# A change to a kernel

A Trainium2 kernel in Tile for eight cores. Each change is traced through the code before it is run; then its result is given, and at the end why.

## The inputs

From the reference program:

~~~python
D_MODEL = 1024
BATCH = 1
SEQ = 512
DEPTH = 2
N_MIXERS = 2
ATTN_PAIRS = ((128, 1), (512, 4), (2048, 16))
N_ATTN_GROUPS = len(ATTN_PAIRS)
HEADS_PER_GROUP = 8
HEAD_DIM = D_MODEL // HEADS_PER_GROUP
ATTN_WIDTH = HEADS_PER_GROUP * HEAD_DIM
QKV_WIDTH = N_ATTN_GROUPS * 3 * ATTN_WIDTH
N_ALIBI_HEADS = N_ATTN_GROUPS * HEADS_PER_GROUP
Q_BLOCK = 128
POOL_WINDOWS = (2, 4, 8, 16)
POOL_GROUPS = len(POOL_WINDOWS)
POOL_GROUP_DIM = D_MODEL // POOL_GROUPS
D_FF = ((8 * D_MODEL + 3 * 256 - 1) // (3 * 256)) * 256
N_ATTN_LAYERS = (DEPTH + 1) // 2
N_POOL_LAYERS = DEPTH // 2
RMS_EPS = 1e-6
kernel_name = "dilated_attn_pool_hybrid_trunk"
_drawn_inputs = setup_float32
def setup_float32(seed: int = 0) -> dict:
    key = jax.random.key(0)
    ks = jax.random.split(key, 13)
    f32 = jnp.float32
    nA, nP = N_ATTN_LAYERS, N_POOL_LAYERS
    return {
        "x": jax.random.normal(ks[0], (BATCH, SEQ, D_MODEL), f32),
        "attn_norm": 1.0 + 0.02 * jax.random.normal(ks[1], (nA, D_MODEL), f32),
        "w_qkv": jax.random.normal(ks[2], (nA, D_MODEL, QKV_WIDTH), f32) * D_MODEL ** -0.5,
        "w_attn_out": jax.random.normal(ks[3], (nA, ATTN_WIDTH, D_MODEL), f32) * ATTN_WIDTH ** -0.5,
        "pool_norm": 1.0 + 0.02 * jax.random.normal(ks[4], (nP, D_MODEL), f32),
        "w_pool_in": jax.random.normal(ks[5], (nP, D_MODEL, D_MODEL), f32) * D_MODEL ** -0.5,
        "w_pool_group": jax.random.normal(ks[6], (nP, POOL_GROUPS, POOL_GROUP_DIM, POOL_GROUP_DIM), f32) * POOL_GROUP_DIM ** -0.5,
        "pool_scale": 0.5 + 0.1 * jax.random.normal(ks[7], (nP, D_MODEL), f32),
        "ffn_norm": 1.0 + 0.02 * jax.random.normal(ks[8], (DEPTH, D_MODEL), f32),
        "w_ffn_gate_up": jax.random.normal(ks[9], (DEPTH, D_MODEL, 2 * D_FF), f32) * D_MODEL ** -0.5,
        "w_ffn_down": jax.random.normal(ks[10], (DEPTH, D_FF, D_MODEL), f32) * D_FF ** -0.5,
        "final_norm": 1.0 + 0.02 * jax.random.normal(ks[11], (D_MODEL,), f32),
    }
def setup_float32(seed=0):
    import zlib
    import numpy as np
    out = dict(_drawn_inputs(seed))
    spreads = {}
    factors = {'attn_norm': 4.712, 'pool_norm': 7.691, 'ffn_norm': 2.917, 'final_norm': 2.83}
    for name, (base, spread) in spreads.items():
        noise = np.random.default_rng([zlib.crc32(name.encode()), seed]).standard_normal(out[name].shape)
        drawn = base * np.exp(spread * noise) if base else spread * noise
        out[name] = __import__('jax').numpy.asarray(drawn.astype(out[name].dtype))
    for name, factor in factors.items():
        out[name] = (out[name] * factor).astype(out[name].dtype)
    return out
def setup_inputs():
    return {k: jnp.asarray(v).astype(jnp.bfloat16) for k, v in setup_float32(0).items()}
~~~

## The kernel

This version passes the check below.

~~~python
import numpy as np
import ml_dtypes
import concourse.bass as bass
import concourse.tile as tile
from concourse import mybir
BF = mybir.dt.bfloat16
F32 = mybir.dt.float32
F32R = mybir.dt.float32r
ALU = mybir.AluOpType
ACTF = mybir.ActivationFunctionType
AX = mybir.AxisListType
GROUP = [list(range(8))]
CORES = ("core_a", "core_b", "hbm")
EPS = 1e-6
ENG = mybir.EngineType
NEG = -1.0e30
def input_shard_spec():
    return {
        "w_attn_out": (None, None, CORES),
        "w_ffn_down": (None, None, CORES),
        "ffn_norm": (None, CORES),
        "pool_norm": (None, CORES),
        "pool_scale": (None, CORES),
    }
def _token_order():
    s = np.arange(128)
    return 4 * (s % 32) + s // 32
def _tables():
    bf = ml_dtypes.bfloat16
    tok = _token_order()
    c_bf = np.eye(128, dtype=np.float32).astype(bf)
    slopes = np.exp2(-8.0 * np.arange(1, 25, dtype=np.float32) / 24).reshape(3, 8)
    sl = np.zeros((8, 128, 3), np.float32)
    for h in range(8):
        sl[h, :, :] = slopes[:, h][None, :]
    q = tok
    dist = np.full((128, 2, 4, 128), NEG, np.float32)
    for v in range(2):
        d = 128 + q[:, None] - q[None, :]
        dist[:, v, 1] = np.where(d <= 128, -d, NEG)
        d = q[:, None] - q[None, :]
        dist[:, v, 2] = np.where(d >= 0, -d, NEG)
        for slot, n in ((0, 2 + v), (3, v)):
            i = 32 * n + q // 4
            j = np.arange(64)
            dd = i[:, None] - j[None, :]
            dist[:, v, slot, 0:64] = np.where(dd >= 0, -4.0 * dd, NEG)
            same = (i[:, None] - j[None, :]) % 4 == 0
            dist[:, v, slot, 64:128] = np.where((dd >= 0) & same, -4.0 * dd, NEG)
    dist = dist.reshape(128, 1024).astype(bf)
    band = np.zeros((8, 128, 3, 128), np.float32)
    for core in range(8):
        w = (2, 4, 8, 16)[core // 2]
        for kind in range(3):
            off = 128 if kind == 2 else 0
            lag = off + q[None, :] - q[:, None]
            cnt = np.minimum(q + 1, w) if kind == 0 else np.full(128, w)
            mat = ((lag >= 0) & (lag < w)) / cnt[None, :].astype(np.float32)
            mat = mat - (lag == 0)
            band[core, :, kind, :] = mat
    band = band.astype(bf)
    sel = np.zeros((128, 260), np.float32)
    p = np.arange(128)
    for n in range(2):
        sel[:, 128 * n : 128 * n + 128] = (p[:, None] % 32 == p[None, :] % 32) & ((p[None, :] % 64) // 32 == n)
    sel[:, 256:260] = p[:, None] // 32 == np.arange(4)[None, :]
    return c_bf, sl, dist, band, sel
def kernel(tc, ins, outs):
    from contextlib import ExitStack
    nc = tc.nc
    pid = nc.partition_id()
    c_bf_np, sl_np, dist_np, band_np, sel_np = _tables()
    t_bf = nc.inline_tensor(c_bf_np, name="t_bf")
    t_sl = nc.inline_tensor(sl_np, name="t_sl")
    t_dist = nc.inline_tensor(dist_np, name="t_dist")
    t_sel = nc.inline_tensor(sel_np, name="t_sel")
    t_band = nc.inline_tensor(band_np, name="t_band")
    x_d = ins["x"][0]
    out_d = outs[0][0]
    wq_d = ins["w_qkv"][0].rearrange("(k p) (b c) -> p k b c", p=128, b=9)
    wo_d = ins["w_attn_out"][0].rearrange("(k p) c -> p k c", p=128)
    wpi_d = ins["w_pool_in"][0].rearrange("(k p) c -> p k c", p=128)
    wpg_d = ins["w_pool_group"][0].rearrange("g (k p) c -> p g k c", p=128)
    wgu_d = [ins["w_ffn_gate_up"][l].rearrange("(k p) (u c) -> p k u c", p=128, u=2) for l in range(2)]
    wd_d = [ins["w_ffn_down"][l].rearrange("(r i) c -> i r c", r=8) for l in range(2)]
    J_ROWS = (128, 128, 96)
    with ExitStack() as ctx:
        sb = ctx.enter_context(tc.sbuf_pool(name="sb", bufs=1))
        wk = ctx.enter_context(tc.sbuf_pool(name="wk", bufs=2))
        ps = ctx.enter_context(tc.psum_pool(name="ps", bufs=1))
        def bank(shape, dtype=F32, name="mm"):
            return ps.tile(shape, dtype, name=name, tag="mm", bufs=8)
        ident_b = sb.tile([128, 128], BF, name="ident_b")
        ident_f = sb.tile([128, 128], F32, name="ident_f")
        ones_r = sb.tile([128, 128], F32R, name="ones_r")
        ones_b = sb.tile([128, 256], BF, name="ones_b")
        sel = sb.tile([128, 260], F32, name="sel")
        slp = sb.tile([128, 3], F32, name="slp")
        dist = sb.tile([128, 2, 4, 128], BF, name="dist", tag="XD")
        bias = sb.tile([128, 2, 4, 128], F32, name="bias")
        band = sb.tile([128, 3, 128], BF, name="band")
        g_rows = sb.tile([8, 128], BF, name="g_rows")
        g_attn_f = sb.tile([128, 8], F32, name="g_attn_f")
        gv_b = sb.tile([128, 4], BF, name="gv_b")
        gv = sb.tile([128, 5], F32, name="gv")
        gfin = sb.tile([128, 128], BF, name="gfin")
        expo = sb.tile([128, 8], F32, name="expo")
        x_nat = [sb.tile([128, 1024], BF, name=f"x_nat{n}", tag=f"X{n}" if n else "weffx") for n in range(4)]
        x_own = sb.tile([128, 4, 128], BF, name="x_own")
        wf = {
            b: sb.tile([128, 8, 128], F32R, name=f"wf{b}", tag=f"W{2 * (b // 3) + b % 3}") for b in (0, 1, 3, 4, 6, 7)
        }
        wv = [sb.tile([128, 8, 128], BF, name=f"wv{g}") for g in range(3)]
        wo = sb.tile([128, 8, 128], BF, name="wo")
        wgu = [[[sb.tile([128, 4, 352], BF, name=f"wgu{l}{u}{a}", tag=f"W{2 * u + a}" if l else f"G{2 * u + a}") for a in range(2)] for u in range(2)] for l in range(2)]
        wd = [[sb.tile([128, 8, 128], BF, name=f"wd{l}{j}", tag=(f"W{4 + j}" if j < 2 else "D3") if l else f"D{j}") for j in range(3)] for l in range(2)]
        wpi = [sb.tile([128, 4, 256], BF, name=f"wpi{a}", tag="XD" if a else "X1") for a in range(2)]
        wpg = sb.tile([128, 2, 128], BF, name="wpg")
        xT = [sb.tile([128, 8, 256], BF, name=f"xT{h}") for h in range(2)]
        xTf = [sb.tile([128, 8, 256], F32R, name=f"xTf{h}") for h in range(2)]
        o_own = [sb.tile([128, 256], BF, name=f"o_own{h}") for h in range(2)]
        o_all = [sb.tile([128, 8, 256], BF, name=f"o_all{h}") for h in range(2)]
        res = [sb.tile([128, 512], F32, name=f"res{s}") for s in range(3)]
        resg = [sb.tile([128, 512], F32, name=f"resg{s}", tag="resg") for s in range(2)]
        xg = [[sb.tile([128, 256], BF, name=f"xg{s}{h}", tag=f"xg{s % 2}{h}") for h in range(2)] for s in range(3)]
        xa = [[sb.tile([128, 8, 256], BF, name=f"xa{s}{h}") for h in range(2)] for s in range(2)]
        xa.append(xa[0])
        ssc = [[sb.tile([128, 2], F32, name=f"ssc{s}{h}") for h in range(2)] for s in range(3)]
        ssa = [[sb.tile([128, 8, 2], F32, name=f"ssa{s}{h}") for h in range(2)] for s in range(3)]
        hT = [[[sb.tile([128, 256], BF, name=f"hT{l}{h}{j}", tag=f"hT{h}{j}") for j in range(3)] for h in range(2)] for l in range(2)]
        hA = [[[sb.tile([128, 8, 256], BF, name=f"hA{h}{j}") for j in range(3)] for h in range(2)]]
        hA.append(hA[0])
        fin = [sb.tile([128, 72], F32, name=f"fin{n}") for n in range(4)]
        fina = [sb.tile([128, 8, 72], F32, name=f"fina{n}") for n in range(4)]
        shared = [t[:] for t in o_all]
        for h in range(2):
            shared += [xa[s][h][:] for s in range(2)] + [ssa[s][h][:] for s in range(3)]
            shared += [hA[0][h][j][:] for j in range(3)]
        shared += [t[:] for t in fina]
        n_sems = 2 + 6 + 6 + 12 + 4
        cc = ctx.enter_context(tc.collective(replica_groups=GROUP, shared_outs=shared, sems=n_sems))
        ctx.enter_context(tc.manual_schedule(engines={ENG.PE, ENG.Activation, ENG.DVE, ENG.Pool, ENG.SP}))
        sem_it = iter(cc.sems)
        def gather(dst, src):
            sem = next(sem_it)
            inc = cc.remote_dma_broadcast_einops(dst, src, remote_sem=sem, repeat="R p f -> S p R f")
            cc.wait_inc(sem, inc, acquire=[dst])
        sent = {}
        st = {}
        def load_x(n):
            nc.sync.dma_start(
                out=x_nat[n][:], in_=x_d[128 * n : 128 * n + 128, :].rearrange("(i c) d -> c i d", c=4)
            )
        def load_wq(b):
            src = wq_d[:, :, b, bass.ds(pid * 128, 128)]
            if b % 3 == 2:
                nc.sync.dma_start(out=wv[b // 3][:], in_=src)
            else:
                st[b] = wk.tile([128, 8, 128], BF, name="wst", tag="y", bufs=4)
                nc.sync.dma_start(out=st[b][:], in_=src)
        def conv(b, eng=None, lo=0, hi=8):
            (eng or nc.gpsimd).tensor_copy(wf[b][:, lo:hi, :], st[b][:, lo:hi, :])
        def load_after(load, inst):
            tc.add_manual_dep(
                load.ins, inst.ins.name,
                mybir.DependencyInfo(mybir.DependencyClass.Sync, mybir.DependencyReason.DATA),
                reason="keeps the exchange ahead of the load",
            )
        def load_gu(l, u, a):
            return nc.sync.dma_start(
                out=wgu[l][u][a][:], in_=wgu_d[l][:, 4 * a : 4 * a + 4, u, bass.ds(pid * 352, 352)]
            )
        def load_down(l, j):
            rows = J_ROWS[j]
            return nc.sync.dma_start(out=wd[l][j][0:rows], in_=wd_d[l][128 * j : 128 * j + rows])
        load_x(0)
        load_x(1)
        nc.scalar.dma_start(out=ident_b[:], in_=t_bf[:, :])
        nc.scalar.dma_start(out=g_rows[:], in_=ins["attn_norm"][0].rearrange("(k p) -> k p", p=128))
        load_wq(0)
        load_wq(1)
        load_x(2)
        load_x(3)
        load_wq(3)
        load_wq(4)
        nc.vector.memset(ones_b[:], 1.0)
        nc.vector.tensor_copy(ones_r[:], ones_b[:, 0:128])
        nc.gpsimd.memset(expo[:], -0.5)
        nc.scalar.preload_act_table(ACTF.Exp)
        def warm(n):
            w = bank([128, 256])
            for _ in range(n):
                nc.tensor.matmul(w[:], lhsT=ones_b[:, 0:128], rhs=ones_b[:], start=True, stop=True)
        def rstd_cols(dst, sumsq, cols):
            t = wk.tile([128, 8], F32, name="rs_t")
            nc.vector.tensor_scalar(t[:, 0:cols], sumsq, 1.0 / 1024, EPS, ALU.mult, ALU.add)
            nc.gpsimd.tensor_tensor(dst, t[:, 0:cols], expo[:, 0:cols], ALU.pow)
        def rows_diag(rcol):
            dg = wk.tile([128, 2, 128], F32R, name="dg")
            for n in range(2):
                nc.vector.tensor_scalar(dg[:, n], ident_f[:], rcol[:, n : n + 1], None, ALU.mult)
            return dg
        def rows_mm(dst, dg):
            pr = bank([128, 256])
            nc.tensor.matmul(pr[:], lhsT=ones_r[:], rhs=dg[:].rearrange("p n t -> p (n t)"), start=True, stop=True)
            nc.scalar.copy(dst, pr[:])
        ss0 = sb.tile([128, 4], F32, name="ss0")
        r0 = sb.tile([128, 4], F32, name="r0")
        rb0 = [sb.tile([128, 256], F32, name=f"rb0{h}") for h in range(2)]
        rv12 = [sb.tile([128, 4], F32, name=f"rv12{h}") for h in range(2)]
        def x_square(n):
            junk = xT[n // 2][:, 4 * (n % 2) : 4 * (n % 2) + 4, :].rearrange("p k t -> p (k t)")
            nc.scalar.activation(junk, x_nat[n][:], ACTF.Square, accum_out=ss0[:, n : n + 1])
        def x_transpose(n, k_act):
            h, lo = n // 2, 128 * (n % 2)
            pt = bank([128, 8, 128], BF)
            for k in range(8):
                nc.tensor.transpose(pt[:, k, :], x_nat[n][:, 128 * k : 128 * k + 128], ident_b[:])
            nc.vector.tensor_tensor(
                xTf[h][:, 0:k_act, lo : lo + 128], pt[:, 0:k_act, :],
                g_attn_f[:, 0:k_act].unsqueeze(2).to_broadcast([128, k_act, 128]), ALU.mult,
            )
            for k in range(k_act, 8):
                nc.scalar.activation(xTf[h][:, k, lo : lo + 128], pt[:, k, :], ACTF.Copy, scale=g_attn_f[:, k : k + 1])
        def x_rstd(h):
            rstd_cols(r0[:, 2 * h : 2 * h + 2], ss0[:, 2 * h : 2 * h + 2], 2)
        def x_cast(h):
            nc.scalar.copy(xT[h][:], xTf[h][:].bitcast(F32))
        def v_masks(h):
            mk = wk.tile([128, 2, 4], F32, name="mk")
            for n in range(2):
                nc.vector.tensor_scalar(mk[:, n], sel[:, 256:260], r0[:, 2 * h + n : 2 * h + n + 1], None, ALU.mult)
            return mk
        def v_scales(h, mk):
            pv = bank([128, 4])
            for n in range(2):
                nc.tensor.matmul(pv[:], lhsT=sel[:, 128 * n : 128 * n + 128], rhs=mk[:, n], start=(n == 0), stop=(n == 1))
            nc.vector.tensor_copy(rv12[h][:], pv[:])
        qT = [[sb.tile([128, 256], F32R if g == 0 else F32, name=f"qT{g}{h}") for h in range(2)] for g in range(3)]
        kT = [[sb.tile([128, 256], F32R if g == 0 else F32, name=f"kT{g}{h}") for h in range(2)] for g in range(3)]
        v0 = [sb.tile([128, 2, 128], BF, name=f"v0{h}") for h in range(2)]
        v12 = [sb.tile([128, 4, 128], BF, name=f"v12{h}") for h in range(2)]
        def qk_mm(g, j, h):
            acc = bank([128, 256])
            w = wf[3 * g + j]
            for k in range(8):
                nc.tensor.matmul(acc[:], lhsT=w[:, k, :], rhs=xTf[h][:, k, :], start=(k == 0), stop=(k == 7))
            return acc
        def qk_evac(g, j, h, acc):
            if j == 0:
                nc.vector.scalar_tensor_tensor(qT[g][h][:], acc[:], 128.0 ** -0.5, rb0[h][:], ALU.mult, ALU.mult)
            else:
                nc.vector.tensor_tensor(kT[g][h][:], acc[:], rb0[h][:], ALU.mult)
        def qk(g, h):
            for j in range(2):
                qk_evac(g, j, h, qk_mm(g, j, h))
        def v_first(h):
            acc = bank([128, 2, 128])
            for n in range(2):
                for k in range(8):
                    nc.tensor.matmul(
                        acc[:, n, :], lhsT=xT[h][:, k, 128 * n : 128 * n + 128], rhs=wv[0][:, k, :],
                        start=(k == 0), stop=(k == 7),
                    )
            for n in range(2):
                nc.scalar.activation(v0[h][:, n, :], acc[:, n, :], ACTF.Copy, scale=r0[:, 2 * h + n : 2 * h + n + 1])
        def v_rest(h):
            acc = bank([128, 4, 128])
            for c in range(4):
                for k in range(8):
                    for g in (1, 2):
                        for n in range(2):
                            at = 64 * (g - 1) + 32 * n
                            nc.tensor.matmul(
                                acc[at : at + 32, c, :], lhsT=xT[h][:, k, 128 * n + 32 * c : 128 * n + 32 * c + 32],
                                rhs=wv[g][:, k, :], start=(k == 0), stop=(k == 7), tile_position=(0, at),
                            )
            nc.vector.tensor_tensor(
                v12[h][:], acc[:], rv12[h][:].unsqueeze(2).to_broadcast([128, 4, 128]), ALU.mult
            )
        def s_mm(n):
            h, lo = n // 2, 128 * (n % 2)
            first = {0: 2, 1: 1, 2: 0, 3: 0}[n]
            s = bank([128, 4, 128])
            q0 = qT[0][h][:, lo : lo + 128]
            if first <= 1:
                m = n - 1
                nc.tensor.matmul(
                    s[:, 1, :], lhsT=q0, rhs=kT[0][m // 2][:, 128 * (m % 2) : 128 * (m % 2) + 128], start=True, stop=True
                )
            nc.tensor.matmul(s[:, 2, :], lhsT=q0, rhs=kT[0][h][:, lo : lo + 128], start=True, stop=True)
            for slot, kh in ((3, h), (0, 0)):
                if slot == 0 and first > 0:
                    continue
                for g in (1, 2):
                    for c in range(4):
                        keys = kT[g][kh][:].rearrange("p (n c i) -> p n c i", n=2, c=4)[:, :, c, :]
                        nc.tensor.matmul(
                            s[32 * c : 32 * c + 32, slot, 64 * (g - 1) : 64 * g],
                            lhsT=qT[g][h][:, lo + 32 * c : lo + 32 * c + 32], rhs=keys, start=True, stop=True,
                            tile_position=(0, 32 * c),
                        )
            return s, slice(first, 4)
        def s_exp(n, s, sl):
            sneg = wk.tile([128, 4, 128], F32, name="sneg", tag="y", bufs=4)
            nmax = wk.tile([128, 1], F32, name="nmax")
            den = wk.tile([128, 1], F32, name="den")
            prob = wk.tile([128, 4, 128], BF, name="prob")
            nc.vector.tensor_tensor(sneg[:, sl, :], s[:, sl, :], bias[:, n % 2, sl, :], ALU.add)
            nc.vector.tensor_reduce(nmax[:], sneg[:, sl, :], AX.XY, ALU.max, negate=True)
            nc.scalar.activation(prob[:, sl, :], sneg[:, sl, :], ACTF.Exp, bias=nmax[:], accum_out=den[:])
            return prob, den, sl
        def s_norm(prob, den, sl):
            nc.vector.reciprocal(den[:], den[:])
            nc.vector.tensor_scalar(prob[:, sl, :], prob[:, sl, :], den[:], None, ALU.mult)
        def p_transpose(prob, den, sl):
            pt = bank([128, 4, 128], BF)
            pT = wk.tile([128, 4, 128], BF, name="pT")
            for t in range(sl.start, 4):
                nc.tensor.transpose(pt[:, t, :], prob[:, t, :], ident_b[:])
            nc.scalar.copy(pT[:, sl, :], pt[:, sl, :])
            return pT
        def pv_mm(n, o, pT, first):
            h, lo = n // 2, 128 * (n % 2)
            ops = [(o[:, lo : lo + 128], v0[h][:, n % 2, :], pT[:, 2, :])]
            if first <= 1:
                ops.append((o[:, lo : lo + 128], v0[(n - 1) // 2][:, (n - 1) % 2, :], pT[:, 1, :]))
            for slot, kh in ((3, h), (0, 0)):
                if slot == 0 and first > 0:
                    continue
                for c in range(4):
                    at = lo + 32 * c
                    ops.append((o[:, at : at + 32], v12[kh][:, c, :], pT[:, slot, 32 * c : 32 * c + 32]))
            for i, (dst, l, r) in enumerate(ops):
                nc.tensor.matmul(dst, lhsT=l, rhs=r, start=(i == 0), stop=(i == len(ops) - 1), skip_group_check=True)
        rcol = [[sb.tile([128, 2], F32, name=f"rcol{s}{h}") for h in range(2)] for s in range(3)]
        rrow = {
            (s, h): sb.tile([128, 256], F32, name=f"rrow{s}{h}", tag=f"rrow{h}") for s in (0, 2) for h in range(2)
        }
        def publish(s, h, acc):
            hs = slice(256 * h, 256 * h + 256)
            x_new = res[s][:, hs]
            if s == 0:
                xg_inst = nc.vector.tensor_scalar(xg[s][h][:], acc[:], gv[:, 0:1], None, ALU.mult)
            else:
                scale = gv[:, 1:2] if s == 1 else gv[:, 4:5]
                xg_inst = nc.vector.scalar_tensor_tensor(xg[s][h][:], acc[:], scale, resg[s - 1][:, hs], ALU.mult, ALU.add)
            sent[s, h] = xg_inst
            gather(xa[s][h][:], xg[s][h][:])
            if s == 0:
                nc.vector.tensor_copy(x_new, acc[:])
            elif s == 1:
                nc.vector.tensor_tensor(x_new, acc[:], res[0][:, hs], ALU.add)
            else:
                nc.vector.scalar_tensor_tensor(x_new, acc[:], gv[:, 3:4], res[1][:, hs], ALU.mult, ALU.add)
            sq = wk.tile([128, 256], BF, name="sq")
            nc.scalar.activation(sq[:], x_new, ACTF.Square)
            if s < 2:
                nc.scalar.activation(resg[s][:, hs], x_new, ACTF.Copy, scale=gv[:, s + 1 : s + 2])
            return sq
        def send_ss(s, h, sq):
            pc = bank([128, 2])
            for n in range(2):
                nc.tensor.matmul(pc[:, n : n + 1], lhsT=sq[:, 128 * n : 128 * n + 128], rhs=ones_b[:, 0:1], start=True, stop=True)
            nc.vector.tensor_copy(ssc[s][h][:], pc[:])
            gather(ssa[s][h][:], ssc[s][h][:])
        def stats(s, h):
            tot = wk.tile([128, 2], F32, name="tot")
            nc.vector.tensor_reduce(tot[:], ssa[s][h][:].rearrange("p r n -> p n r"), AX.X, ALU.add)
            rstd_cols(rcol[s][h][:], tot[:], 2)
        def w_out(h):
            acc = bank([128, 256])
            for n in range(2):
                nc.tensor.matmul(
                    acc[:, 128 * n : 128 * n + 128], lhsT=x_own[:, 2 * h + n, :], rhs=ident_b[:],
                    start=(n == 0), stop=False, skip_group_check=True,
                )
            for k in range(8):
                nc.tensor.matmul(acc[:], lhsT=wo[:, k, :], rhs=o_all[h][:, k, :], start=False, stop=(k == 7), skip_group_check=True)
            return acc
        def gu_mm(l, h, u, j):
            rows = J_ROWS[j]
            cs = slice(128 * j, 128 * j + rows)
            p = bank([128, 256])
            for k in range(8):
                nc.tensor.matmul(p[0:rows], lhsT=wgu[l][u][k // 4][:, k % 4, cs], rhs=xa[2 * l][h][:, k, :], start=(k == 0), stop=(k == 7))
            return p
        def gu_evac(l, h, j, pg, pu):
            rows = J_ROWS[j]
            r = rrow[2 * l, h]
            gn = wk.tile([128, 256], F32, name="gn")
            sg = wk.tile([128, 256], F32, name="sg")
            nc.vector.tensor_tensor(gn[0:rows], pg[0:rows], r[0:rows], ALU.mult)
            nc.scalar.activation(sg[0:rows], gn[0:rows], ACTF.Silu)
            nc.vector.tensor_tensor(sg[0:rows], sg[0:rows], r[0:rows], ALU.mult)
            sent[l, h, j] = nc.vector.tensor_tensor(hT[l][h][j][0:rows], pu[0:rows], sg[0:rows], ALU.mult)
            gather(hA[l][h][j][0:rows], hT[l][h][j][0:rows])
        def gate_up(l, h, mid, tail):
            pend = None
            for j in range(3):
                pg = gu_mm(l, h, 0, j)
                for f in mid.get(j, ()):
                    f()
                if pend:
                    gu_evac(l, h, *pend)
                pu = gu_mm(l, h, 1, j)
                pend = (j, pg, pu)
                if j > 0 or 1 not in mid:
                    gu_evac(l, h, *pend)
                    pend = None
                for f in tail.get(j, ()):
                    f()
        def down(l, h, between=()):
            acc = bank([128, 256])
            i = 0
            for j in range(3):
                rows = J_ROWS[j]
                for k in range(8):
                    nc.tensor.matmul(acc[:], lhsT=wd[l][j][0:rows, k, :], rhs=hA[l][h][j][0:rows, k, :], start=(i == 0), stop=(i == 23))
                    i += 1
                if j == 0:
                    for f in between:
                        f()
            return acc
        weff = sb.tile([128, 8, 128], BF, name="weff", tag="weffx")
        wpT = [sb.tile([128, 1024], BF, name=f"wpT{c}", tag=f"X{2 + c}") for c in range(2)]
        def fold_transpose(c):
            pt = bank([128, 8, 128], BF)
            for k in range(8):
                nc.tensor.transpose(pt[:, k, :], wpi[k // 4][:, k % 4, 128 * c : 128 * c + 128], ident_b[:])
            nc.scalar.copy(wpT[c][:].rearrange("p (k m) -> p k m", k=8), pt[:])
        def fold_mm(a):
            acc = bank([128, 4, 128])
            for k in range(4):
                for c in range(2):
                    kk = 4 * a + k
                    nc.tensor.matmul(acc[:, k, :], lhsT=wpT[c][:, 128 * kk : 128 * kk + 128], rhs=wpg[:, c, :], start=(c == 0), stop=(c == 1))
            nc.vector.tensor_copy(weff[:, 4 * a : 4 * a + 4, :], acc[:])
        vp = [sb.tile([128, 128], BF, name=f"vp{n}") for n in range(4)]
        def pool_in(h):
            accs = []
            for n in range(2):
                acc = bank([128, 128])
                for k in range(8):
                    nc.tensor.matmul(acc[:], lhsT=xa[1][h][:, k, 128 * n : 128 * n + 128], rhs=weff[:, k, :], start=(k == 0), stop=(k == 7))
                accs.append(acc)
            return accs
        def pool_band(h, accs):
            nc.vector.tensor_scalar(vp[2 * h][:], accs[0][:], rcol[1][h][:, 0:1], None, ALU.mult)
            nc.scalar.activation(vp[2 * h + 1][:], accs[1][:], ACTF.Copy, scale=rcol[1][h][:, 1:2])
            acc = bank([128, 256])
            for n in (2 * h, 2 * h + 1):
                lo = 128 * (n % 2)
                nc.tensor.matmul(acc[:, lo : lo + 128], lhsT=vp[n][:], rhs=band[:, 0 if n == 0 else 1, :], start=True, stop=(n == 0))
                if n > 0:
                    nc.tensor.matmul(acc[:, lo : lo + 128], lhsT=vp[n - 1][:], rhs=band[:, 2, :], start=False, stop=True)
            return acc
        def down_last(n):
            h, lo = n // 2, 128 * (n % 2)
            acc = bank([128, 128])
            nc.tensor.matmul(acc[:], lhsT=res[2][:, 128 * n : 128 * n + 128], rhs=ident_f[:], start=True, stop=False)
            i = 0
            for j in range(3):
                rows = J_ROWS[j]
                for k in range(8):
                    nc.tensor.matmul(acc[:], lhsT=hA[1][h][j][0:rows, k, lo : lo + 128], rhs=wd[1][j][0:rows, k, :], start=False, stop=(i == 23))
                    i += 1
            junk = wk.tile([128, 128], BF, name="junk2")
            nc.scalar.activation(junk[:], acc[:], ACTF.Square, accum_out=fin[n][:, 64:65])
            nc.vector.tensor_tensor(fin[n][:, 0:64].bitcast(BF), acc[:], gfin[:], ALU.mult)
            gather(fina[n][:, :, 0:65], fin[n][:, 0:65])
        def finish(n):
            tot = wk.tile([128, 1], F32, name="ftot")
            rf = wk.tile([128, 1], F32, name="frs")
            nc.vector.tensor_reduce(tot[:], fina[n][:, :, 64], AX.X, ALU.add)
            rstd_cols(rf[:], tot[:], 1)
            y = wk.tile([128, 8, 128], BF, name="y", tag="y", bufs=4)
            nc.vector.tensor_scalar(y[:], fina[n][:, :, 0:64].bitcast(BF), rf[:], None, ALU.mult)
            rows = out_d[128 * n : 128 * n + 128, :].rearrange("(i c) d -> c i d", c=4)
            nc.sync.dma_start(out=rows, in_=y[:].rearrange("p r f -> p (r f)"))
        grp = pid // 2
        load_wq(6)
        load_wq(7)
        nc.sync.dma_start(out=sel[:], in_=t_sel[:, :])
        nc.sync.dma_start(out=slp[:], in_=t_sl[bass.ds(pid, 1), :, :].squeeze(0))
        nc.sync.dma_start(out=dist[:].rearrange("p a b c -> p (a b c)"), in_=t_dist[:, :])
        load_wq(2)
        load_wq(5)
        load_wq(8)
        nc.sync.dma_start(out=wo[:], in_=wo_d)
        for n in range(4):
            nc.sync.dma_start(
                out=x_own[:, n, :],
                in_=x_d[128 * n : 128 * n + 128, bass.ds(pid * 128, 128)].rearrange("(i c) d -> c i d", c=4),
            )
        for i, nm in enumerate((("ffn_norm", 0), ("pool_norm", 0), ("ffn_norm", 1), ("pool_scale", 0))):
            nc.sync.dma_start(out=gv_b[:, i : i + 1], in_=ins[nm[0]][nm[1]].rearrange("(p o) -> p o", o=1))
        for a in range(2):
            for u in range(2):
                load_gu(0, u, a)
        load_down(0, 0)
        warm(16)
        pg8 = bank([128, 8], BF)
        nc.tensor.transpose(pg8[:], g_rows[:], ident_b[0:8, 0:8])
        nc.vector.tensor_copy(g_attn_f[:], pg8[:])
        nc.vector.tensor_copy(ident_f[:], ident_b[:])
        x_square(0)
        x_square(1)
        x_transpose(0, 5)
        x_rstd(0)
        conv(0, nc.vector, 0, 4)
        conv(0, None, 4, 8)
        x_transpose(1, 5)
        dg = rows_diag(r0[:, 0:2])
        warm(6)
        a0 = qk_mm(0, 0, 0)
        conv(1)
        x_transpose(2, 5)
        a1 = qk_mm(0, 1, 0)
        x_transpose(3, 5)
        rows_mm(rb0[0][:], dg)
        qk_evac(0, 0, 0, a0)
        qk_evac(0, 1, 0, a1)
        x_square(2)
        x_square(3)
        conv(3)
        b0 = qk_mm(0, 0, 1)
        conv(4)
        b1 = qk_mm(0, 1, 1)
        x_rstd(1)
        dg = rows_diag(r0[:, 2:4])
        qk(1, 0)
        x_cast(0)
        conv(6)
        conv(7)
        b2 = qk_mm(1, 0, 1)
        rows_mm(rb0[1][:], dg)
        b3 = qk_mm(1, 1, 1)
        qk_evac(0, 0, 1, b0)
        qk_evac(0, 1, 1, b1)
        qk_evac(1, 0, 1, b2)
        mk = [v_masks(h) for h in range(2)]
        nc.vector.tensor_scalar(bias[:, :, 1:3, :], dist[:, :, 1:3, :], slp[:, 0:1], None, ALU.mult)
        for v in range(2):
            nc.gpsimd.tensor_scalar(bias[:, v, 0:4:3, 0:64], dist[:, v, 0:4:3, 0:64], slp[:, 1:2], None, ALU.mult)
            nc.gpsimd.tensor_scalar(bias[:, v, 0:4:3, 64:128], dist[:, v, 0:4:3, 64:128], slp[:, 2:3], None, ALU.mult)
        qk_evac(1, 1, 1, b3)
        qk(2, 0)
        x_cast(1)
        v_scales(0, mk[0])
        v_scales(1, mk[1])
        s0 = s_mm(0)
        s1 = s_mm(1)
        p0 = s_exp(0, *s0)
        p1 = s_exp(1, *s1)
        v_first(0)
        s_norm(*p0)
        s_norm(*p1)
        v_rest(0)
        t0 = p_transpose(*p0)
        t1 = p_transpose(*p1)
        o = bank([128, 256])
        pv_mm(0, o, t0, 2)
        pv_mm(1, o, t1, 1)
        done_a = nc.vector.tensor_copy(o_own[0][:], o[:])
        gather(o_all[0][:], o_own[0][:])
        for j in (1, 2):
            load_after(load_down(0, j), done_a)
        qk(2, 1)
        s2 = s_mm(2)
        s3 = s_mm(3)
        nc.vector.tensor_copy(gv[:, 0:4], gv_b[:])
        nc.vector.tensor_tensor(gv[:, 4:5], gv[:, 2:3], gv[:, 3:4], ALU.mult)
        p2 = s_exp(2, *s2)
        wo_a = w_out(0)
        sq0 = publish(0, 0, wo_a)
        p3 = s_exp(3, *s3)
        for a in range(2):
            load_after(
                nc.sync.dma_start(out=wpi[a][:], in_=wpi_d[:, 4 * a : 4 * a + 4, bass.ds(grp * 256, 256)]),
                sent[0, 0],
            )
        nc.sync.dma_start(
            out=wpg[:], in_=wpg_d[:, bass.ds(grp, 1), :, bass.ds((pid % 2) * 128, 128)].squeeze(1)
        )
        v_first(1)
        send_ss(0, 0, sq0)
        s_norm(*p2)
        s_norm(*p3)
        v_rest(1)
        t2 = p_transpose(*p2)
        t3 = p_transpose(*p3)
        nc.scalar.preload_act_table(ACTF.Silu)
        o = bank([128, 256])
        pv_mm(2, o, t2, 0)
        pv_mm(3, o, t3, 0)
        done_b = nc.vector.tensor_copy(o_own[1][:], o[:])
        gather(o_all[1][:], o_own[1][:])
        for a in range(2):
            load_after(load_gu(1, a, 0), done_b)
        hold = {}
        def rows_prep(s, h):
            stats(s, h)
            hold[s, h] = rows_diag(rcol[s][h])
        def rows_put(s, h):
            return lambda: rows_mm(rrow[s, h][:], hold[s, h])
        def late_w_out():
            hold["sq"] = publish(0, 1, w_out(1))
            for a in range(2):
                load_after(load_gu(1, a, 1), sent[0, 1])
        rows_prep(0, 0)
        gate_up(
            0, 0, {1: [rows_put(0, 0), late_w_out], 2: [lambda: fold_transpose(0), lambda: fold_transpose(1)]},
            {1: [lambda: send_ss(0, 1, hold["sq"])]},
        )
        for j in range(2):
            load_after(load_down(1, j), sent[0, 0, 2])
        nc.sync.dma_start(out=band[:], in_=t_band[bass.ds(pid, 1), :, :, :].squeeze(0))
        rows_prep(0, 1)
        fold_mm(0)
        fold_mm(1)
        gate_up(0, 1, {1: [rows_put(0, 1)]}, {})
        load_after(load_down(1, 2), sent[0, 1, 0])
        nc.sync.dma_start(
            out=gfin[:], in_=ins["final_norm"][bass.ds(pid * 128, 128)].partition_broadcast(128)
        )
        sqa = publish(1, 0, down(0, 0))
        acc = down(0, 1, [lambda: send_ss(1, 0, sqa)])
        stats(1, 0)
        sqb = publish(1, 1, acc)
        pin = pool_in(0)
        send_ss(1, 1, sqb)
        sqa = publish(2, 0, pool_band(0, pin))
        stats(1, 1)
        pin = pool_in(1)
        send_ss(2, 0, sqa)
        sqb = publish(2, 1, pool_band(1, pin))
        rows_prep(2, 0)
        gate_up(
            1, 0, {0: [lambda: send_ss(2, 1, sqb)], 1: [rows_put(2, 0)], 2: [lambda: rows_prep(2, 1)]}, {}
        )
        gate_up(1, 1, {1: [rows_put(2, 1)]}, {})
        down_last(0)
        down_last(1)
        finish(0)
        down_last(2)
        finish(1)
        down_last(3)
        finish(2)
        finish(3)
~~~

## The check

Each version is built for the chip and then run in the instruction-level simulator with its race detector on. The run must end, and the outputs must be finite and agree with the reference within bounds. A version can fail by a data race, a semaphore race, a deadlock, NaN or inf, wrong values, a read of memory that it has not written, or a refusal by the build. The simulator fills memory that was never written with NaN and refuses most reads of bytes that still belong to an earlier tile. Tile gives a tile its slot at its first write; tiles of one tag take their slots in the order in which the code first writes them, while other ready work may be reordered; a deadlock over slots is found when the kernel is built.

## Change 1, to the kernel above

~~~diff
--- before.py
+++ after.py
@@ -3,6 +3,7 @@
 import concourse.bass as bass
 import concourse.tile as tile
 from concourse import mybir
+from concourse.masks import make_identity
 BF = mybir.dt.bfloat16
 F32 = mybir.dt.float32
 F32R = mybir.dt.float32r
@@ -28,7 +29,6 @@
 def _tables():
     bf = ml_dtypes.bfloat16
     tok = _token_order()
-    c_bf = np.eye(128, dtype=np.float32).astype(bf)
     slopes = np.exp2(-8.0 * np.arange(1, 25, dtype=np.float32) / 24).reshape(3, 8)
     sl = np.zeros((8, 128, 3), np.float32)
     for h in range(8):
@@ -64,13 +64,12 @@
     for n in range(2):
         sel[:, 128 * n : 128 * n + 128] = (p[:, None] % 32 == p[None, :] % 32) & ((p[None, :] % 64) // 32 == n)
     sel[:, 256:260] = p[:, None] // 32 == np.arange(4)[None, :]
-    return c_bf, sl, dist, band, sel
+    return sl, dist, band, sel
 def kernel(tc, ins, outs):
     from contextlib import ExitStack
     nc = tc.nc
     pid = nc.partition_id()
-    c_bf_np, sl_np, dist_np, band_np, sel_np = _tables()
-    t_bf = nc.inline_tensor(c_bf_np, name="t_bf")
+    sl_np, dist_np, band_np, sel_np = _tables()
     t_sl = nc.inline_tensor(sl_np, name="t_sl")
     t_dist = nc.inline_tensor(dist_np, name="t_dist")
     t_sel = nc.inline_tensor(sel_np, name="t_sel")
@@ -91,10 +90,11 @@
         def bank(shape, dtype=F32, name="mm"):
             return ps.tile(shape, dtype, name=name, tag="mm", bufs=8)
         ident_b = sb.tile([128, 128], BF, name="ident_b")
-        ident_f = sb.tile([128, 128], F32, name="ident_f")
+        ident_r = sb.tile([128, 128], F32R, name="ident_r")
+        ident_f = ident_r[:].bitcast(F32)
         ones_r = sb.tile([128, 128], F32R, name="ones_r")
         ones_b = sb.tile([128, 256], BF, name="ones_b")
-        sel = sb.tile([128, 260], F32, name="sel")
+        sel = sb.tile([128, 260], F32, name="sel", tag="rrow1")
         slp = sb.tile([128, 3], F32, name="slp")
         dist = sb.tile([128, 2, 4, 128], BF, name="dist", tag="XD")
         bias = sb.tile([128, 2, 4, 128], F32, name="bias")
@@ -120,23 +120,23 @@
         xTf = [sb.tile([128, 8, 256], F32R, name=f"xTf{h}") for h in range(2)]
         o_own = [sb.tile([128, 256], BF, name=f"o_own{h}") for h in range(2)]
         o_all = [sb.tile([128, 8, 256], BF, name=f"o_all{h}") for h in range(2)]
-        res = [sb.tile([128, 512], F32, name=f"res{s}") for s in range(3)]
-        resg = [sb.tile([128, 512], F32, name=f"resg{s}", tag="resg") for s in range(2)]
+        res = [sb.tile([128, 512], F32R if s == 2 else F32, name=f"res{s}") for s in range(3)]
+        resg = [[sb.tile([128, 256], F32, name=f"resg{s}{h}", tag=f"resg{h}") for h in range(2)] for s in range(2)]
         xg = [[sb.tile([128, 256], BF, name=f"xg{s}{h}", tag=f"xg{s % 2}{h}") for h in range(2)] for s in range(3)]
         xa = [[sb.tile([128, 8, 256], BF, name=f"xa{s}{h}") for h in range(2)] for s in range(2)]
         xa.append(xa[0])
         ssc = [[sb.tile([128, 2], F32, name=f"ssc{s}{h}") for h in range(2)] for s in range(3)]
-        ssa = [[sb.tile([128, 8, 2], F32, name=f"ssa{s}{h}") for h in range(2)] for s in range(3)]
+        ssa = [[sb.tile([128, 9, 2], F32, name=f"ssa{s}{h}") for h in range(2)] for s in range(3)]
         hT = [[[sb.tile([128, 256], BF, name=f"hT{l}{h}{j}", tag=f"hT{h}{j}") for j in range(3)] for h in range(2)] for l in range(2)]
         hA = [[[sb.tile([128, 8, 256], BF, name=f"hA{h}{j}") for j in range(3)] for h in range(2)]]
         hA.append(hA[0])
-        fin = [sb.tile([128, 72], F32, name=f"fin{n}") for n in range(4)]
-        fina = [sb.tile([128, 8, 72], F32, name=f"fina{n}") for n in range(4)]
+        fin = [sb.tile([128, 65], F32, name=f"fin{n}") for n in range(4)]
+        fina = [sb.tile([128, 9, 65], F32, name=f"fina{n}") for n in range(4)]
         shared = [t[:] for t in o_all]
         for h in range(2):
-            shared += [xa[s][h][:] for s in range(2)] + [ssa[s][h][:] for s in range(3)]
+            shared += [xa[s][h][:] for s in range(2)] + [ssa[s][h][:, 0:8] for s in range(3)]
             shared += [hA[0][h][j][:] for j in range(3)]
-        shared += [t[:] for t in fina]
+        shared += [t[:, 0:8] for t in fina]
         n_sems = 2 + 6 + 6 + 12 + 4
         cc = ctx.enter_context(tc.collective(replica_groups=GROUP, shared_outs=shared, sems=n_sems))
         ctx.enter_context(tc.manual_schedule(engines={ENG.PE, ENG.Activation, ENG.DVE, ENG.Pool, ENG.SP}))
@@ -147,8 +147,8 @@
             cc.wait_inc(sem, inc, acquire=[dst])
         sent = {}
         st = {}
-        def load_x(n):
-            nc.sync.dma_start(
+        def load_x(n, eng):
+            eng.dma_start(
                 out=x_nat[n][:], in_=x_d[128 * n : 128 * n + 128, :].rearrange("(i c) d -> c i d", c=4)
             )
         def load_wq(b):
@@ -173,32 +173,35 @@
         def load_down(l, j):
             rows = J_ROWS[j]
             return nc.sync.dma_start(out=wd[l][j][0:rows], in_=wd_d[l][128 * j : 128 * j + rows])
-        load_x(0)
-        load_x(1)
-        nc.scalar.dma_start(out=ident_b[:], in_=t_bf[:, :])
+        load_x(0, nc.scalar)
+        load_x(1, nc.scalar)
+        make_identity(nc, ident_b[:])
         nc.scalar.dma_start(out=g_rows[:], in_=ins["attn_norm"][0].rearrange("(k p) -> k p", p=128))
         load_wq(0)
         load_wq(1)
-        load_x(2)
-        load_x(3)
+        load_x(2, nc.sync)
+        load_x(3, nc.sync)
         load_wq(3)
         load_wq(4)
         nc.vector.memset(ones_b[:], 1.0)
         nc.vector.tensor_copy(ones_r[:], ones_b[:, 0:128])
         nc.gpsimd.memset(expo[:], -0.5)
+        for h in range(2):
+            for s in range(3):
+                nc.gpsimd.memset(ssa[s][h][:, 8, :], EPS)
+        for n in range(4):
+            nc.gpsimd.memset(fina[n][:, 8, 64:65], EPS)
         nc.scalar.preload_act_table(ACTF.Exp)
         def warm(n):
             w = bank([128, 256])
             for _ in range(n):
                 nc.tensor.matmul(w[:], lhsT=ones_b[:, 0:128], rhs=ones_b[:], start=True, stop=True)
         def rstd_cols(dst, sumsq, cols):
-            t = wk.tile([128, 8], F32, name="rs_t")
-            nc.vector.tensor_scalar(t[:, 0:cols], sumsq, 1.0 / 1024, EPS, ALU.mult, ALU.add)
-            nc.gpsimd.tensor_tensor(dst, t[:, 0:cols], expo[:, 0:cols], ALU.pow)
+            nc.gpsimd.tensor_tensor(dst, sumsq, expo[:, 0:cols], ALU.pow)
         def rows_diag(rcol):
             dg = wk.tile([128, 2, 128], F32R, name="dg")
             for n in range(2):
-                nc.vector.tensor_scalar(dg[:, n], ident_f[:], rcol[:, n : n + 1], None, ALU.mult)
+                nc.vector.tensor_scalar(dg[:, n], ident_f, rcol[:, n : n + 1], None, ALU.mult)
             return dg
         def rows_mm(dst, dg):
             pr = bank([128, 256])
@@ -213,16 +216,20 @@
             nc.scalar.activation(junk, x_nat[n][:], ACTF.Square, accum_out=ss0[:, n : n + 1])
         def x_transpose(n, k_act):
             h, lo = n // 2, 128 * (n % 2)
-            pt = bank([128, 8, 128], BF)
+            pt = [bank([128, k_act, 128], BF), bank([128, 8 - k_act, 128], BF)]
             for k in range(8):
-                nc.tensor.transpose(pt[:, k, :], x_nat[n][:, 128 * k : 128 * k + 128], ident_b[:])
+                dst = pt[0][:, k, :] if k < k_act else pt[1][:, k - k_act, :]
+                nc.tensor.transpose(dst, x_nat[n][:, 128 * k : 128 * k + 128], ident_b[:])
             nc.vector.tensor_tensor(
-                xTf[h][:, 0:k_act, lo : lo + 128], pt[:, 0:k_act, :],
+                xTf[h][:, 0:k_act, lo : lo + 128], pt[0][:],
                 g_attn_f[:, 0:k_act].unsqueeze(2).to_broadcast([128, k_act, 128]), ALU.mult,
             )
             for k in range(k_act, 8):
-                nc.scalar.activation(xTf[h][:, k, lo : lo + 128], pt[:, k, :], ACTF.Copy, scale=g_attn_f[:, k : k + 1])
+                nc.scalar.activation(
+                    xTf[h][:, k, lo : lo + 128], pt[1][:, k - k_act, :], ACTF.Copy, scale=g_attn_f[:, k : k + 1]
+                )
         def x_rstd(h):
+            nc.vector.tensor_scalar(ss0[:, 2 * h : 2 * h + 2], ss0[:, 2 * h : 2 * h + 2], 1.0 / 1024, EPS, ALU.mult, ALU.add)
             rstd_cols(r0[:, 2 * h : 2 * h + 2], ss0[:, 2 * h : 2 * h + 2], 2)
         def x_cast(h):
             nc.scalar.copy(xT[h][:], xTf[h][:].bitcast(F32))
@@ -344,7 +351,7 @@
                 xg_inst = nc.vector.tensor_scalar(xg[s][h][:], acc[:], gv[:, 0:1], None, ALU.mult)
             else:
                 scale = gv[:, 1:2] if s == 1 else gv[:, 4:5]
-                xg_inst = nc.vector.scalar_tensor_tensor(xg[s][h][:], acc[:], scale, resg[s - 1][:, hs], ALU.mult, ALU.add)
+                xg_inst = nc.vector.scalar_tensor_tensor(xg[s][h][:], acc[:], scale, resg[s - 1][h][:], ALU.mult, ALU.add)
             sent[s, h] = xg_inst
             gather(xa[s][h][:], xg[s][h][:])
             if s == 0:
@@ -354,16 +361,16 @@
             else:
                 nc.vector.scalar_tensor_tensor(x_new, acc[:], gv[:, 3:4], res[1][:, hs], ALU.mult, ALU.add)
             sq = wk.tile([128, 256], BF, name="sq")
-            nc.scalar.activation(sq[:], x_new, ACTF.Square)
+            nc.scalar.activation(sq[:], x_new.bitcast(F32) if s == 2 else x_new, ACTF.Square)
             if s < 2:
-                nc.scalar.activation(resg[s][:, hs], x_new, ACTF.Copy, scale=gv[:, s + 1 : s + 2])
+                nc.gpsimd.tensor_scalar(resg[s][h][:], x_new, gv[:, s + 1 : s + 2], None, ALU.mult)
             return sq
         def send_ss(s, h, sq):
             pc = bank([128, 2])
             for n in range(2):
                 nc.tensor.matmul(pc[:, n : n + 1], lhsT=sq[:, 128 * n : 128 * n + 128], rhs=ones_b[:, 0:1], start=True, stop=True)
-            nc.vector.tensor_copy(ssc[s][h][:], pc[:])
-            gather(ssa[s][h][:], ssc[s][h][:])
+            nc.vector.tensor_scalar(ssc[s][h][:], pc[:], 1.0 / 1024, None, ALU.mult)
+            gather(ssa[s][h][:, 0:8], ssc[s][h][:])
         def stats(s, h):
             tot = wk.tile([128, 2], F32, name="tot")
             nc.vector.tensor_reduce(tot[:], ssa[s][h][:].rearrange("p r n -> p n r"), AX.X, ALU.add)
@@ -418,7 +425,7 @@
                 for k in range(8):
                     nc.tensor.matmul(acc[:], lhsT=wd[l][j][0:rows, k, :], rhs=hA[l][h][j][0:rows, k, :], start=(i == 0), stop=(i == 23))
                     i += 1
-                if j == 0:
+                if j == 1:
                     for f in between:
                         f()
             return acc
@@ -445,9 +452,10 @@
                     nc.tensor.matmul(acc[:], lhsT=xa[1][h][:, k, 128 * n : 128 * n + 128], rhs=weff[:, k, :], start=(k == 0), stop=(k == 7))
                 accs.append(acc)
             return accs
-        def pool_band(h, accs):
+        def pool_scaled(h, accs):
             nc.vector.tensor_scalar(vp[2 * h][:], accs[0][:], rcol[1][h][:, 0:1], None, ALU.mult)
             nc.scalar.activation(vp[2 * h + 1][:], accs[1][:], ACTF.Copy, scale=rcol[1][h][:, 1:2])
+        def pool_band(h):
             acc = bank([128, 256])
             for n in (2 * h, 2 * h + 1):
                 lo = 128 * (n % 2)
@@ -458,7 +466,7 @@
         def down_last(n):
             h, lo = n // 2, 128 * (n % 2)
             acc = bank([128, 128])
-            nc.tensor.matmul(acc[:], lhsT=res[2][:, 128 * n : 128 * n + 128], rhs=ident_f[:], start=True, stop=False)
+            nc.tensor.matmul(acc[:], lhsT=res[2][:, 128 * n : 128 * n + 128], rhs=ident_r[:], start=True, stop=False)
             i = 0
             for j in range(3):
                 rows = J_ROWS[j]
@@ -466,16 +474,16 @@
                     nc.tensor.matmul(acc[:], lhsT=hA[1][h][j][0:rows, k, lo : lo + 128], rhs=wd[1][j][0:rows, k, :], start=False, stop=(i == 23))
                     i += 1
             junk = wk.tile([128, 128], BF, name="junk2")
-            nc.scalar.activation(junk[:], acc[:], ACTF.Square, accum_out=fin[n][:, 64:65])
+            nc.scalar.activation(junk[:], acc[:], ACTF.Square, scale=1.0 / 32, accum_out=fin[n][:, 64:65])
             nc.vector.tensor_tensor(fin[n][:, 0:64].bitcast(BF), acc[:], gfin[:], ALU.mult)
-            gather(fina[n][:, :, 0:65], fin[n][:, 0:65])
+            gather(fina[n][:, 0:8, 0:65], fin[n][:, 0:65])
         def finish(n):
             tot = wk.tile([128, 1], F32, name="ftot")
             rf = wk.tile([128, 1], F32, name="frs")
             nc.vector.tensor_reduce(tot[:], fina[n][:, :, 64], AX.X, ALU.add)
             rstd_cols(rf[:], tot[:], 1)
             y = wk.tile([128, 8, 128], BF, name="y", tag="y", bufs=4)
-            nc.vector.tensor_scalar(y[:], fina[n][:, :, 0:64].bitcast(BF), rf[:], None, ALU.mult)
+            nc.vector.tensor_scalar(y[:], fina[n][:, 0:8, 0:64].bitcast(BF), rf[:], None, ALU.mult)
             rows = out_d[128 * n : 128 * n + 128, :].rearrange("(i c) d -> c i d", c=4)
             nc.sync.dma_start(out=rows, in_=y[:].rearrange("p r f -> p (r f)"))
         grp = pid // 2
@@ -499,20 +507,20 @@
             for u in range(2):
                 load_gu(0, u, a)
         load_down(0, 0)
-        warm(16)
+        warm(11)
         pg8 = bank([128, 8], BF)
         nc.tensor.transpose(pg8[:], g_rows[:], ident_b[0:8, 0:8])
         nc.vector.tensor_copy(g_attn_f[:], pg8[:])
-        nc.vector.tensor_copy(ident_f[:], ident_b[:])
+        nc.vector.tensor_copy(ident_r[:], ident_b[:])
         x_square(0)
         x_square(1)
         x_transpose(0, 5)
+        conv(0, None, 4, 8)
         x_rstd(0)
+        x_transpose(1, 5)
         conv(0, nc.vector, 0, 4)
-        conv(0, None, 4, 8)
-        x_transpose(1, 5)
         dg = rows_diag(r0[:, 0:2])
-        warm(6)
+        warm(8)
         a0 = qk_mm(0, 0, 0)
         conv(1)
         x_transpose(2, 5)
@@ -584,10 +592,10 @@
             out=wpg[:], in_=wpg_d[:, bass.ds(grp, 1), :, bass.ds((pid % 2) * 128, 128)].squeeze(1)
         )
         v_first(1)
-        send_ss(0, 0, sq0)
         s_norm(*p2)
         s_norm(*p3)
         v_rest(1)
+        send_ss(0, 0, sq0)
         t2 = p_transpose(*p2)
         t3 = p_transpose(*p3)
         nc.scalar.preload_act_table(ACTF.Silu)
@@ -610,8 +618,10 @@
                 load_after(load_gu(1, a, 1), sent[0, 1])
         rows_prep(0, 0)
         gate_up(
-            0, 0, {1: [rows_put(0, 0), late_w_out], 2: [lambda: fold_transpose(0), lambda: fold_transpose(1)]},
-            {1: [lambda: send_ss(0, 1, hold["sq"])]},
+            0, 0, {
+                1: [rows_put(0, 0), late_w_out, lambda: fold_transpose(0), lambda: fold_transpose(1)],
+                2: [lambda: send_ss(0, 1, hold["sq"])],
+            }, {},
         )
         for j in range(2):
             load_after(load_down(1, j), sent[0, 0, 2])
@@ -629,15 +639,17 @@
         stats(1, 0)
         sqb = publish(1, 1, acc)
         pin = pool_in(0)
+        pool_scaled(0, pin)
         send_ss(1, 1, sqb)
-        sqa = publish(2, 0, pool_band(0, pin))
+        sqa = publish(2, 0, pool_band(0))
         stats(1, 1)
         pin = pool_in(1)
+        pool_scaled(1, pin)
         send_ss(2, 0, sqa)
-        sqb = publish(2, 1, pool_band(1, pin))
+        sqb = publish(2, 1, pool_band(1))
         rows_prep(2, 0)
         gate_up(
-            1, 0, {0: [lambda: send_ss(2, 1, sqb)], 1: [rows_put(2, 0)], 2: [lambda: rows_prep(2, 1)]}, {}
+            1, 0, {1: [rows_put(2, 0), lambda: send_ss(2, 1, sqb)], 2: [lambda: rows_prep(2, 1)]}, {}
         )
         gate_up(1, 1, {1: [rows_put(2, 1)]}, {})
         down_last(0)
~~~

### Trace

1. The hunks, in order.
- Import of `make_identity`; `c_bf` and `t_bf` go; `_tables` returns four values.
- `ident_r` (F32R) replaces `ident_f`, which becomes a bitcast AP; `sel` takes tag `rrow1`.
- `res[2]` becomes F32R; `resg` splits by half, tags `resg0`/`resg1`; `ssa` is [128,9,2]; `fin` 65 wide; `fina` [128,9,65]; the shared list takes rows 0:8.
- `load_x` takes an engine; EPS memsets of row 8; `rstd_cols` keeps only the pow.
- `x_transpose` uses two banks; `x_rstd` scales `ss0` in place.
- `publish`: `resg` on Pool, Square through a bitcast; `send_ss` scales by 1/1024.
- `down` calls `between` at j=1; `pool_scaled` splits off; `down_last` uses `ident_r` and scale 1/32; `finish` slices 0:8.
- Reordered: conv, x_rstd, warm counts, `send_ss(0,0)`, the folds, `send_ss(0,1)`, `send_ss(2,1)`.

2. Names. `t_bf` had one reader, the removed DMA. `ident_f[:]` was used in `rows_diag`, `down_last` and the copy; all three change. The four returned tables match the four names unpacked. `fina` is indexed in the gather, in `finish` and in the memset only, all with the new shape.

3. Who writes `ident_b` before `nc.tensor.transpose(pg8[:], g_rows[:], ident_b[0:8, 0:8])`? `make_identity(nc, ident_b[:])` stands earlier in the trace. Its body is not printed; by name and argument it fills the tile, and Tile orders the PE read after its writes. `ident_r` is copied from it by VectorE, and `rows_diag` reads that same tile through the bitcast, after the copy. The AP is formed before the slot exists, as the `shared` APs are, and is symbolic.

4. The norm arithmetic. First norm: `ss0` columns 0:2 are multiplied by 1/1024 and have EPS added, once, then pow -0.5. `x_rstd(0)` follows both squares and `x_rstd(1)` follows squares 2 and 3, on other columns. Later norms: `ssc` holds sum/1024, eight peers land in rows 0..7, row 8 holds EPS, and the reduce over nine rows gives mean + EPS. Final: Square with scale 1/32 gives x²/1024 by the activation formula func(scale·in), and row 8, column 64 holds EPS. No path adds EPS twice or drops the 1/1024.

5. Is row 8 written before it is read? The Pool memsets cover `ssa[s][h][:, 8, :]` for all six tiles and `fina[n][:, 8, 64:65]` for all four. `finish` reads column 64 of nine rows and data columns of rows 0:8 only, so the unwritten 64 words of row 8 are never read. Could a remote write collide with the memset? Gather destinations are rows 0:8, bytes 0..63 of `ssa`; row 8 is bytes 64..71. In `fina`, rows 0..7 end at byte 2080, and the memset word is at 2080+256. The bytes are disjoint, and the Pool-to-VectorE read is a tracked dependency on a tile region the gather does not replace.

6. The `fina` bitcast: 64 F32 become 128 BF, row step 65 words becomes 130 BF elements. The bf16 operand is element-aligned, as the Trainium skill's SBUF page asks. `y` is [128,8,128], matching.

7. Does `sel` under tag `rrow1` free its slot in time? `sel` is 1040 bytes, the slot grows by 32 with padding. First writes in order: `sel` DMA, `rrow[0,1]`, `rrow[2,1]`. The last readers of `sel` are `v_masks` on VectorE and `v_scales` on PE, both long before `gate_up(0, 1, ...)`, where `rrow[0,1]` is written. `rrow[2,1]` follows the last `gu_evac(0,1,...)`. No cycle.

8. `resg`, one slot per half. `resg[0][0]` is written in publish(0,0) by Pool and read by the VectorE `xg` of publish(1,0), after which publish(1,0) writes `resg[1][0]`; it is read in publish(2,0). Half 1 runs the same way. The Pool operands are `res[0]` or `res[1]` and `gv`, all in SBUF, so the no-PSUM rule is kept. `gv` is filled before publish(0,0). The Pool queue in publish(1,0) waits on `x_new`, which needs `down(0, 0)` on PE and the VectorE work ahead of it.

9. `res[2]` as F32R: VectorE writes it as F32R, as it does `qT[0]`; only the Square reads it as F32. `down_last` multiplies F32R by F32R, 128 by 128, both operands alike, then bf16 matmuls follow with start=False in the same bank. The identity rhs adds no error beyond F32R rounding, and the result goes to bf16 output.

10. PSUM slots, early part, in first-write order: w 1, pg8 2, x_transpose(0) 3-4, x_transpose(1) 5-6, w 7, a0 8, x_transpose(2) 9-10, a1 11, x_transpose(3) 12-13, rb0 rows 14. Number 9 needs 1, released by PE alone. Numbers 10 to 14 need pg8 and the first two transposes evacuated, whose VectorE and ACT copies stand before. Live at 14: a0, a1, four transpose pieces at most, the rows bank, and perhaps w: eight at most. The ACT copies of transposes 2 and 3 stand before the `rows_mm` copy, and `dg` comes earlier on VectorE. b0 and b1 each need a free slot, and w and the evacuated transpose pieces come free; a0's evacuation waits for `rb0[0]`, already issued. No cycle. The sizes are 1280 and 768 bytes, inside a bank; each piece is read by one engine.

11. PSUM slots in `gate_up(0,0,...)`: at j=1, pg0, pu0, pg1, then the rows bank, w_out(1), two fold transposes: seven live, eight with pu1 if nothing has been freed. `gu_evac` of j=0 precedes pu1 and needs `rrow`, already copied by ACT. The fold copies on ACT wait for `wpi`, whose loads stand earlier on SP and depend on `sent[0,0]`, already traced. `wpT` tags X2 and X3 were freed after the transposes and squares. At j=2 `send_ss(0,1)` sees pg2 and its own bank beside any remnants of j=1. `hold["sq"]` is set in mid[1], before mid[2]. At l=1, j=1: pg0, pu0, pg1, rows, pc: five.

12. Semaphores: one is drawn per gather from `sem_it`. Totals stay 2+6+6+12+4 = 30 and every core traces the same order, so each gather still has its own. Does any consumer now precede its gather? `rows_prep(0,0)` follows `send_ss(0,0)`; `rows_prep(0,1)` follows gate_up(0,0); `stats(1,0)` follows `down(0,1)`, which sends at j=1; `rows_prep(2,1)` at mid[2] follows `send_ss(2,1)` at mid[1]. All hold.

13. `sq` with two buffers: sq(2,0) needs sq(1,0) released by `send_ss(1,0)`, and sq(2,1) needs sq(1,1), released by `send_ss(1,1)`; both are issued before. `pool_scaled` writes `vp` before `pool_band` reads it, h=1 also reading `vp[1]` from h=0. The space change is a net shrink apart from small `ssa` and `fina` growth.

14. Outlook: nothing traced leads to a failure. The riskiest access is the nine-row reduce over partly remote-written tiles, closed by the memsets of row 8 before the exchanges. What is left is the unprinted body of `make_identity` and the sliced shared list. The forecast is a pass.

Verdict before the run: it passes the check (chance of passing: 86 in 100).

### Result

The version passed the check.

## Why change 1 passed

A near version deadlocked:

~~~text
concourse.bass_interp.DeadlockException: Deadlock detected!
Tile resg1_169 (needed by I-1333, InstTensorScalarPtr from kernel.py::366) is waiting for a slot of tag 'resg' of pool 'sb' (bufs=1); all of that tag's slots are held by resg0_168.
If the tiles on a line above must be live at the same time, raise bufs= for their tag or give some of them another tag.
Core 0, ins I-1355, InstRemoteDMABroadcastHostgenTriggerAnt from kernel.py::146 deadlocked waiting for instruction I-1333, InstTensorScalarPtr from kernel.py::366 to start in instruction I-1355
[cut]
~~~

From that version to this one:

~~~diff
--- before.py
+++ after.py
@@ -122,5 +122,5 @@
         o_all = [sb.tile([128, 8, 256], BF, name=f"o_all{h}") for h in range(2)]
         res = [sb.tile([128, 512], F32R if s == 2 else F32, name=f"res{s}") for s in range(3)]
-        resg = [sb.tile([128, 512], F32, name=f"resg{s}", tag="resg") for s in range(2)]
+        resg = [[sb.tile([128, 256], F32, name=f"resg{s}{h}", tag=f"resg{h}") for h in range(2)] for s in range(2)]
         xg = [[sb.tile([128, 256], BF, name=f"xg{s}{h}", tag=f"xg{s % 2}{h}") for h in range(2)] for s in range(3)]
         xa = [[sb.tile([128, 8, 256], BF, name=f"xa{s}{h}") for h in range(2)] for s in range(2)]
@@ -352,5 +352,5 @@
             else:
                 scale = gv[:, 1:2] if s == 1 else gv[:, 4:5]
-                xg_inst = nc.vector.scalar_tensor_tensor(xg[s][h][:], acc[:], scale, resg[s - 1][:, hs], ALU.mult, ALU.add)
+                xg_inst = nc.vector.scalar_tensor_tensor(xg[s][h][:], acc[:], scale, resg[s - 1][h][:], ALU.mult, ALU.add)
             sent[s, h] = xg_inst
             gather(xa[s][h][:], xg[s][h][:])
@@ -364,5 +364,5 @@
             nc.scalar.activation(sq[:], x_new.bitcast(F32) if s == 2 else x_new, ACTF.Square)
             if s < 2:
-                nc.gpsimd.tensor_scalar(resg[s][:, hs], x_new, gv[:, s + 1 : s + 2], None, ALU.mult)
+                nc.gpsimd.tensor_scalar(resg[s][h][:], x_new, gv[:, s + 1 : s + 2], None, ALU.mult)
             return sq
         def send_ss(s, h, sq):
~~~

The easiest place to break was `resg`, because this change moves its write from `nc.scalar.activation` to `nc.gpsimd.tensor_scalar`. The line that keeps it right is `resg = [[sb.tile([128, 256], F32, name=f"resg{s}{h}", tag=f"resg{h}")...`. Each half has its own slot, so for its slot the write of `resg[1][0]` in `publish(1, 0)` needs only the `xg` instruction of that same publish, earlier on VectorE.

In the near version one [128, 512] tile held both halves. The message shows I-1333 needing `resg1` while `resg0` holds the only slot. `resg0` is last read by the `xg` instruction of `publish(1, 1)`. Ahead of that on VectorE stands the reduce of `stats(1, 0)`. The `cc.wait_inc` call holds no engine itself, but this reduce reads the acquired `ssa[1][0]`, so it waits for the gather of `send_ss(1, 0)`.

The message has a remote broadcast's trigger, I-1355, waiting for I-1333 to start. It is likely the trigger of the gather in `send_ss(1, 0)`, the first gather traced after I-1333, queued on Pool behind it; its engine is not printed. So the circle closes.

The starting kernel also shared one slot, but wrote it on ACT. Its Square stands ahead of the stalled copy, so the statistics could be sent and VectorE could reach the last read. The rule, from the message: a first write waits while all of its tag's slots are held.

The trace in hindsight. Step 8 decided it: "one slot per half", with the `xg` reader of `publish(1, 0)` ahead of the write. It did not ask what a Pool write stalled on a slot would hold back, which is the near version's failure; the fact it gives still closes it.

Step 2 is false in one word: `fina` is indexed in the shared list as well, so "only" misses a use. That use, `t[:, 0:8]`, fits the new shape too, so nothing followed from it. 

The recount agrees: 30 gathers, 2080 bytes to row 8 of `fina`, 1280 and 768 bytes in the transposes.

Step 3 rested on the unprinted body of `make_identity`, and the outlook left the sliced shared list open. The simulator pass settles both for the check, not for a chip.

To carry over. When a write into a tag with one slot moves to another engine, find the last reader of the tile holding the slot, and check that nothing this reader waits for, a gather's trigger included, is queued behind the write on its new engine.
